# A change to a kernel

A Trainium2 kernel in Tile. Each change is traced through the code before it is run; then its result is given, and at the end why.

## The inputs

From the reference program:

~~~python
D_MODEL = 1024
BATCH = 1
SEQ = 256
DEPTH = 2
DEC_BATCH = 1
DEC_SEQ = 512
PAST_LEN = 128
GRID_W = 64
EPS = 1e-6
SSD_HEADS = 16
SSD_HEAD_DIM = 64
SSD_WIDTH = SSD_HEADS * SSD_HEAD_DIM
SSD_GROUPS = 4
SSD_STATE = 128
SSD_CONV = 5
SSD_CHUNK = 128
SSD_CONV_CH = SSD_WIDTH + 2 * SSD_GROUPS * SSD_STATE
DT_MIN = 0.001
DT_MAX = 0.1
GLA_HEADS = 4
GLA_DK = 64
GLA_DV = 128
GLA_QK_WIDTH = GLA_HEADS * GLA_DK
GLA_WIDTH = GLA_HEADS * GLA_DV
GLA_RANK = 16
GLA_TAU = 16.0
GLA_CHUNK = 64
ATT_HEADS = 8
ATT_KV_HEADS = 2
ATT_HEAD_DIM = 64
ATT_WIDTH = ATT_HEADS * ATT_HEAD_DIM
ATT_KV_WIDTH = ATT_KV_HEADS * ATT_HEAD_DIM
ROPE_THETA = 10000.0
ROPE_N_FREQ = ATT_HEAD_DIM // 4
Q_BLOCK = 128
N_BRANCH = 3
D_FF = -(-8 * D_MODEL // (3 * 256)) * 256
IN_SIZES = (SSD_WIDTH, SSD_CONV_CH, 2 * SSD_HEADS,
            GLA_QK_WIDTH, GLA_QK_WIDTH, GLA_WIDTH, GLA_WIDTH, 2 * GLA_RANK,
            ATT_WIDTH, ATT_KV_WIDTH, ATT_KV_WIDTH,
            N_BRANCH * D_MODEL)
~~~

The reference program's inputs, by name, type and shape:

~~~text
x_prompt: float32 [1, 256, 1024]
x_sample: float32 [1, 512, 1024]
w_in: float32 [2, 1024, 8512]
conv_w: float32 [2, 5, 2048]
conv_b: float32 [2, 2048]
ssd_a_log_f: float32 [2, 16]
ssd_a_log_b: float32 [2, 16]
ssd_dt_bias_f: float32 [2, 16]
ssd_dt_bias_b: float32 [2, 16]
ssd_d: float32 [2, 16]
ssd_norm_w: float32 [2, 1024]
gla_w2_f: float32 [2, 16, 256]
gla_b_f: float32 [2, 256]
gla_w2_b: float32 [2, 16, 256]
gla_b_b: float32 [2, 256]
gla_norm_w: float32 [2, 128]
att_q_norm_w: float32 [2, 64]
att_k_norm_w: float32 [2, 64]
w_br_ssd: float32 [2, 1024, 1024]
w_br_gla: float32 [2, 512, 1024]
w_br_attn: float32 [2, 512, 1024]
w_out: float32 [2, 1024, 1024]
norm1_w: float32 [2, 1024]
norm2_w: float32 [2, 1024]
w_ffn_in: float32 [2, 1024, 5632]
w_ffn_out: float32 [2, 2816, 1024]
final_norm_w: float32 [1024]
~~~

## The kernel

This version passes the check below. Parts that the changes do not touch are left out, as marked.

~~~python
import heapq
from contextlib import contextmanager
import numpy as np
import concourse.bass as bass
import concourse.tile as tile
from concourse import mybir
F32 = mybir.dt.float32
F32R = mybir.dt.float32r
I32 = mybir.dt.int32
AF = mybir.ActivationFunctionType
ALU = mybir.AluOpType
AX = mybir.AxisListType
P = 128
D = 1024
L = 2
TA, TB = 256, 512
T = TA + TB
NT = T // P
HT = T // 2
# ... lines 20 to 26 left out
GRID_W = 64
CW = T + 2
# ... lines 29 to 70 left out
class View:
# ... lines 72 to 79 left out
    def __getitem__(self, idx):
# ... lines 81 to 83 left out
        for i, (n, s) in enumerate(self.dims):
            o = 0 if (i == 0 and self.buf.space in "SP") else 1
            x = idx[i] if i < len(idx) else slice(None)
            if isinstance(x, slice):
                a, b, st = x.indices(n)
# ... lines 89 to 93 left out
    def bitcast(self, dt):
        return self._new(self.dims, self.off, dt, ("bitcast", dt))
    def unsqueeze(self, i):
        d = list(self.dims)
        d.insert(i, (1, 0))
        return self._new(d, self.off, self.dtype, ("unsqueeze", i))
    def to_broadcast(self, shape):
        d = [(n, s if m == n else 0) for n, (m, s) in zip(shape, self.dims)]
        return self._new(d, self.off, self.dtype, ("to_broadcast", list(shape)))
    def rearrange(self, pat, **kw):
        lhs, rhs = (self._parse(x) for x in pat.split("->"))
        size, stride = dict(kw), {}
        for names, (n, s) in zip(lhs, self.dims):
            known = 1
            for x in names:
                known *= size.get(x, 1)
            for x in names:
                size.setdefault(x, n // known)
            for x in reversed(names):
                stride[x] = s
                s *= size[x]
        dims = []
        for names in rhs:
            names = [x for x in names if size[x] != 1] or names[:1]
            n, s = 1, stride[names[-1]]
            for x in reversed(names):
                assert stride[x] == s * n, pat
                n *= size[x]
            dims.append((n, s))
        return self._new(dims, self.off, self.dtype, ("rearrange", pat, kw))
# ... lines 124 to 205 left out
        self.phase, self.name, self.space, self.bufs, self.fifo = phase, name, space, bufs, fifo
# ... lines 207 to 219 left out
class Plan:
# ... lines 221 to 226 left out
    def tile(self, phase, shape, dtype, tag, bufs=1, space="S", fifo=True):
        key = (phase, tag)
        if key not in self.tags:
            self.tags[key] = Tag(phase, tag, space, bufs, fifo)
        t = self.tags[key]
        n = 1
        for x in shape[1:]:
            n *= x
        t.size = max(t.size, n)
        b = Buf(self, space, shape, dtype, t)
        t.queue.append(b)
        return b.view()
# ... lines 239 to 251 left out
        deps, bufs = set(), set()
# ... lines 253 to 279 left out
        op.bufs = [b for b in bufs if b.tag is not None]
# ... lines 281 to 450 left out
    def take(self, op):
        new = [b for b in op.bufs if b.slot is None]
# ... lines 453 to 474 left out
            self.homes[space, kind] = (sbuf if space == "S" else psum).tile([P, n], kind, tag=f"base{kind}",
                                                                            name=f"base_{space}_{len(self.homes)}")
# ... lines 477 to 488 left out
        self.plan, self.phase, self.space, self.bufs, self.fifo = plan, phase, space, bufs, fifo
    def tile(self, shape, dtype, tag, name=None, bufs=None):
        return self.plan.tile(self.phase, shape, dtype, tag, bufs or self.bufs, self.space, self.fifo)
class Builder:
# ... lines 493 to 496 left out
        self.pe, self.act, self.dve, self.pool, self.sp = (
            Proxy(self.plan, e) for e in ("tensor", "scalar", "vector", "gpsimd", "sync"))
    def phase(self):
        self.plan.phases += 1
        self.mp = Pool(self.plan, self.plan.phases)
# ... lines 502 to 518 left out
    def gemm_a(self, units, acts, halves=((0, 1),)):
        ws = [self.early.pop(u) if u in self.early else self.wunit(*u) for u in units]
        ps = self.pg.tile([P, 1024], F32, tag="g")
        kt = len(acts)
        for hs, ks in [(hs, ks) for hs in halves for ks in (range(kt - 1), range(kt - 1, kt))]:
            for wi, ais in ((0, (0, 1)), (1, (0,))):
                for k in ks:
                    w = ws[k // 4][wi][:, (k % 4) * P:(k % 4 + 1) * P]
                    for ai in ais:
                        for h in hs:
# ... lines 529 to 553 left out
    def evac_extra(self, i, t, o):
# ... lines 555 to 558 left out
        else:
            d = self.gin[:, t, 64:128].rearrange("p (x c) -> p x c", x=2)
            self.dve.tensor_scalar(out=d[:, :, 16 * (i - 2):16 * (i - 1)],
                                   in0=o.unsqueeze(1).to_broadcast([P, 2, 16]), scalar1=col, scalar2=None,
                                   op0=ALU.mult)
    def split(self, src, pool, taghi, taglo, wcol=None, lo_engine=None):
        hi = pool[0].tile([P, T], F32R, tag=taghi, name=taghi)
        lo = pool[1].tile([P, T], F32R, tag=taglo, name=taglo)
        if wcol is None:
            self.act.activation(hi, src, AF.Copy)
            (lo_engine or self.lo_eng).tensor_tensor(out=lo, in0=src, in1=hi.bitcast(F32), op=ALU.subtract)
        else:
            self.act.activation(hi, src, AF.Copy, scale=wcol)
            self.dve.scalar_tensor_tensor(out=lo, in0=src, scalar=wcol, in1=hi.bitcast(F32),
                                           op0=ALU.mult, op1=ALU.subtract)
        return hi, lo
    def sumsq(self, src, accs, last, eng=None, which=0):
# ... lines 576 to 579 left out
        elif len(accs) <= which:
            accs.append(self.mp.tile([P, T], F32, tag=f"acc{which}"))
            self.act.activation(accs[which], src, AF.Square)
        else:
            sq = self.ev.tile([P, T], F32, tag="eb")
            self.act.activation(sq, src, AF.Square)
            (eng or self.pool).tensor_tensor(out=accs[which], in0=accs[which], in1=sq, op=ALU.add)
    def rstd(self, accs, nat, pool=None, ts=(0, NT)):
        with self.first():
            a, b = ts
            r = (pool or self.cp).tile([P, (b - a) * P], F32, tag="rstd")
            ps = self.pm.tile([P, 512], F32, tag="ma")
            for t in range(a, b):
                for i, acc in enumerate(accs):
                    self.pe.matmul(ps[:, t:t + 1], lhsT=acc[:, t * P:(t + 1) * P], rhs=self.ones[:, 0:1],
                                   start=(i == 0), stop=(i == len(accs) - 1))
            self.act.activation(nat[:, a:b], ps[:, a:b], AF.Sqrt, scale=1.0 / D, bias=self.eps)
            self.dve.reciprocal(out=nat[:, a:b], in_=nat[:, a:b])
            for c in range(a, b, 4):
                e = min(c + 4, b)
                pb = self.pm.tile([P, 512], F32, tag="mb")
                for t in range(c, e):
                    self.pe.matmul(pb[:, (t - c) * P:(t - c + 1) * P], lhsT=nat[:, t:t + 1].to_broadcast([P, P]),
                                   rhs=self.ident, start=True, stop=True)
                self.dve.tensor_copy(r[:, (c - a) * P:(e - a) * P], pb[:, :(e - c) * P])
        return r
    def new_nat(self):
        return self.cp.tile([P, NT], F32, tag="nat", bufs=2)
    def prm(self, c, n=1):
        return self.prms[self.l][:, c:c + n]
    def run(self):
        tc, nc, plan = self.tc, self.nc, self.plan
        with tc.tile_pool(name="dp", bufs=1, space=bass.MemoryType.DRAM) as dp:
            self.dp = dp
            self.cp = self.wp = self.ev = Pool(plan, 0)
# ... lines 615 to 620 left out
                    tc.tile_pool(name="ps", bufs=1, space=bass.MemoryType.PSUM) as ps:
                plan.emit(tc, sb, ps)
    def record(self):
# ... lines 624 to 626 left out
        acc = []
# ... lines 628 to 630 left out
        for k in range(KD):
            with self.first():
# ... lines 633 to 636 left out
                self.sp.dma_start(x, self.a["xT"][k])
                self.x1.append(self.split(x, (self.op, self.op), "op", "op", wcol=self.prm(C_N1 + k)))
            self.sumsq(x, acc, False, (self.pool, self.dve)[k % 2], k % 2)
        self.xsrc = [self.a["xT"][k] for k in range(KD)]
        self.acc = acc
# ... lines 642 to 644 left out
    def consts(self):
        c = self.cp
        self.ident = c.tile([P, P], F32, tag="ident")
        self.sp.dma_start(self.ident, self.a["ident"])
# ... lines 649 to 653 left out
        self.sp.dma_start(self.gdm, self.a["gdm"])
# ... lines 655 to 658 left out
        gmf = self.ev.tile([P, T], F32, tag="ld")
        self.sp.dma_start(gmf[:, :P], self.a["gmb"])
        self.gmb = c.tile([P, P], I32, tag="gmb")
        self.dve.tensor_copy(self.gmb, gmf[:, :P])
        self.prms = []
        for l in range(L):
            t = c.tile([P, NPRM], F32, tag=f"prm{l}")
            with self.first():
                self.sp.dma_start(t, self.a["prm"][l])
            self.prms.append(t)
    def layer(self, l):
# ... lines 670 to 673 left out
        self.d_gv = dram("d_gv", [2, NT, P, 256])
# ... lines 675 to 678 left out
        self.d_ce = dram("d_ce", [2, 16, NT])
# ... lines 680 to 682 left out
        self.rows = self.cp.tile([P, 144], F32, tag="rows")
        self.sp.dma_start(self.rows, self.a["rows"][l:l + 1, :].to_broadcast([P, 144]))
        rnat = self.new_nat()
        self.rnat = rnat
        self.r1 = self.rstd(self.acc, rnat)
        self.phase()
        self.gla_qk(0)
        self.gin = self.cp.tile([P, NT, P], F32, tag="sn")
        self.pool.memset(self.gin, 0.0)
        self.att_tables()
        kn = self.mp.tile([P, NT, P], F32, tag="kn")
        vn = self.mp.tile([P, NT, P], F32, tag="vn")
        def evac(t, o):
            self.act.activation(kn[:, t, :], o[:, 0:P], AF.Copy, scale=rnat[:, t:t + 1])
            self.act.activation(vn[:, t, :], o[:, P:2 * P], AF.Copy, scale=rnat[:, t:t + 1])
        self.gemm_b(l, "akv", 0, evac)
        kT = self.att_keys(kn)
        self.o_att = []
        for j in range(2):
            q = self.mp.tile([P, NT, 256], F32, tag="q", bufs=2)
            self.gemm_b(l, "aq", j, lambda t, o, q=q: self.act.activation(
                q[:, t, :], o, AF.Copy, scale=rnat[:, t:t + 1]))
            self.att_group(j, q, vn, kT)
        self.gla_v(0)
        self.gate_inputs()
        self.ssd_dt()
        for m in range(1, 4):
            self.gla_qk(m)
        self.gla_v(1)
        for m in range(4):
            ps = self.gemm_in(l, "gog", m)
            with self.first():
                ea = self.ev.tile([P, T], F32, tag="ea", bufs=2)
                self.dve.tensor_tensor(out=ea, in0=ps, in1=self.r1, op=ALU.mult)
                self.act.activation(ea, ea, AF.Silu)
                self.sp.dma_start(self.d_gog[m], ea)
        self.phase()
        self.gla_consts()
        o_gla = []
        for p in range(2):
            o_gla += self.gla_pair(p)
        for m in range(8):
# ... lines 725 to 732 stand in the diff
            for c0 in (0, TA + 2, T + 4):
                self.pool.memset(r[:, c0:c0 + 2], 0.0)
            self.raws.append(r)
        nb = 0
        for g in range(4):
            x = self.ssd_inputs(g)
            self.ssd_group(g, *x)
            for _ in range((1, 3, 2, 2)[g]):
                self.gate_branch("g1", "bg", nb, self.o_gla, self.d_part[nb], self.d_part2[nb])
                nb += 1
        self.phase()
        self.lo_eng = self.dve
        acc = []
        yz = []
        for m in range(8):
            ps = self.gemm_in(l, "z", m)
            ea = self.ev.tile([P, T], F32, tag="ea", bufs=2)
            self.dve.tensor_tensor(out=ea, in0=ps, in1=self.r1, op=ALU.mult)
            self.act.activation(ea, ea, AF.Silu)
            y = self.ev.tile([P, T], F32, tag="ld")
            self.sp.dma_start(y, self.d_y[m])
            self.dve.tensor_tensor(out=ea, in0=ea, in1=y, op=ALU.mult)
            pair = self.mp.tile([P, 2, T], F32R, tag="yz", bufs=8)
            hi, lo = pair[:, 0, :], pair[:, 1, :]
            wc = self.prm(C_SW + m)
            self.act.activation(hi, ea, AF.Copy, scale=wc)
            self.dve.scalar_tensor_tensor(out=lo, in0=ea, scalar=wc, in1=hi.bitcast(F32),
                                           op0=ALU.mult, op1=ALU.subtract)
            yz.append((hi, lo))
            self.sumsq(ea, acc, False)
        rs = self.rstd(acc, self.new_nat(), pool=self.mp)
# ... lines 764 to 766 left out
        acc = []
        x2 = []
        for m in range(8):
            ps = self.gemm_a([(l, "wo", m, 0), (l, "wo", m, 1)], mg)
            x = self.ev.tile([P, T], F32, tag="ld")
            self.sp.dma_start(x, self.xsrc[m])
            self.dve.tensor_tensor(out=x, in0=ps, in1=x, op=ALU.add)
            self.sp.dma_start(self.d_x2[m], x)
            x2.append(self.split(x, (self.op, self.op), "op", "op", wcol=self.prm(C_N2 + m)))
            self.sumsq(x, acc, False)
        r2 = self.rstd(acc, self.new_nat())
# ... lines 778 to 780 left out
        acc = []
        x1 = []
        for ci, (c0, n) in enumerate(FF_CHUNKS):
            hid = []
            for j in range(c0, c0 + n):
                psg = self.gemm_a([(l, "fg", j, 0), (l, "fg", j, 1)], x2)
# ... lines 787 to 789 left out
                psu = self.gemm_a([(l, "fu", j, 0), (l, "fu", j, 1)], x2)
# ... lines 791 to 795 left out
                self.act.activation(hi, ea, AF.Copy)
                self.dve.tensor_tensor(out=lo, in0=ea, in1=hi.bitcast(F32), op=ALU.subtract)
                hid.append((hi, lo))
            for m in range(8):
                us = [(l, "fo", m, c0 // 4 + q) for q in range(-(-n // 4))]
                if last and ci == len(FF_CHUNKS) - 1 and m == 7:
                    self.finish(self.gemm_a(us, hid, ((0,), (1,))), xa, acc)
                    break
                ps = self.gemm_a(us, hid)
                if ci == 0:
                    xa[m] = self.mp.tile([P, T], F32, tag=f"xa{m}")
                    self.sp.dma_start(xa[m], self.d_x2[m])
                self.dve.tensor_tensor(out=xa[m], in0=ps, in1=xa[m], op=ALU.add)
                if ci == len(FF_CHUNKS) - 1:
                    if not last:
                        self.sp.dma_start(self.d_x[m], xa[m])
# ... lines 812 to 814 left out
                        self.sumsq(xa[m], acc, False)
                    else:
                        self.sumsq(xa[m], acc, False)
                        self.act.activation(xa[m], xa[m], AF.Copy, scale=self.prm(C_FN + m))
        self.x1, self.acc = x1, acc
        self.lo_eng = self.pool
        self.xsrc = [self.d_x[m] for m in range(8)]
    def finish(self, ps, xa, acc):
        nat = self.new_nat()
        sq = self.ev.tile([P, T], F32, tag="eb")
        for h in range(2):
            hs = slice(h * HT, (h + 1) * HT)
            self.dve.tensor_tensor(out=xa[7][:, hs], in0=ps[:, hs], in1=xa[7][:, hs], op=ALU.add)
            self.act.activation(sq[:, hs], xa[7][:, hs], AF.Square)
            self.act.activation(xa[7][:, hs], xa[7][:, hs], AF.Copy, scale=self.prm(C_FN + 7))
            rf = self.rstd(acc + [sq], nat, ts=(3 * h, 3 * h + 3))
            for m in range(8):
                eng = self.pool if m in (0, 2, 4) else self.dve
                eng.tensor_tensor(out=xa[m][:, hs], in0=xa[m][:, hs], in1=rf, op=ALU.mult)
                self.sp.dma_start(self.a["yT"][m, :, hs], xa[m][:, hs])
    def gla_qk(self, m):
        ps = self.gemm_in(self.l, "gqk", m)
        with self.first():
# ... lines 838 to 842 left out
            self.sp.dma_start(self.d_gqk[m], ea)
    def gla_v(self, j):
        def evac(t, o):
            ea = self.ev.tile([P, T], F32, tag="ea", bufs=2)
            self.act.activation(ea[:, :256], o, AF.Copy, scale=self.rnat[:, t:t + 1])
            self.sp.dma_start(self.d_gv[j, t], ea[:, :256])
        self.gemm_b(self.l, "gv", j, evac)
    def gate_inputs(self):
        dtg = self.ev.tile([P, T], F32, tag="eb")
        for a, b in ((0, 4), (4, 6)):
            ps = self.pm.tile([P, 512], F32, tag="ma")
            for t in range(a, b):
                self.pe.transpose(ps[:, (t - a) * P:(t - a + 1) * P], self.gin[:, t, :], self.ident)
            self.dve.tensor_copy(dtg[:, a * P:b * P], ps[:, :(b - a) * P])
        self.dtg = dtg
        gh = self.ev.tile([P, T], F32R, tag="ld")
        self.act.activation(gh[64:128], dtg[64:128], AF.Copy)
        self.glr = self.cp.tile([P, T], F32R, tag="glr")
        self.act.activation(self.glr[0:64], dtg[64:128], AF.Copy)
        self.dve.tensor_tensor(out=self.glr[64:128], in0=dtg[64:128], in1=gh[64:128].bitcast(F32), op=ALU.subtract)
    def gate_branch(self, gname, bname, m, acts, part_in, part_out, rs=None):
        l = self.l
        ps = self.gemm_in(l, gname, m)
# ... lines 866 to 872 left out
        with self.first():
            self.dve.tensor_tensor(out=ea, in0=ps2, in1=ea, op=ALU.mult)
            if part_in is not None:
                pi = self.ev.tile([P, T], F32, tag="ld")
                self.sp.dma_start(pi, part_in)
                self.pool.tensor_tensor(out=ea, in0=ea, in1=pi, op=ALU.add)
            if part_out is not None:
                self.sp.dma_start(part_out, ea)
# ... lines 881 to 883 left out
            self.act.activation(hi, ea, AF.Copy)
            self.pool.tensor_tensor(out=lo, in0=ea, in1=hi.bitcast(F32), op=ALU.subtract)
        return hi, lo
    def att_tables(self):
        mp = self.mp
        cs = self.ev.tile([P, 2, 4, 64], F32, tag="ea", bufs=2)
        self.sp.dma_start(cs, self.a["rope"])
        self.rtab = []
        for i in range(2):
            w = self.rows[:, 16 + 64 * i:80 + 64 * i]
            t = mp.tile([P, 2, 4, 64], F32, tag=f"rt{i}")
            self.pool.tensor_tensor(out=t[:, 0], in0=cs[:, 0], in1=w.unsqueeze(1).to_broadcast([P, 4, 64]),
# ... lines 896 to 902 left out
    def qk_rstd(self, src, nh, tag):
        mp = self.mp
        ss = mp.tile([P, NT, nh], F32, tag="ss" + tag, bufs=2)
        for t in range(NT):
            sq = mp.tile([P, 256], F32, tag="qsq", bufs=2)
            self.act.activation(sq[:, :64 * nh], src[:, t, :], AF.Square)
            self.dve.tensor_reduce(out=ss[:, t, :], in_=sq[:, :64 * nh].rearrange("p (h d) -> p h d", d=64),
                                    axis=AX.X, op=ALU.add)
        self.act.activation(ss, ss, AF.Sqrt, scale=1.0 / 64, bias=self.eps)
        self.dve.reciprocal(out=ss, in_=ss)
        return ss
    def rope(self, src, t, nh, r, tab):
        mp = self.mp
# ... lines 916 to 922 left out
        self.dve.tensor_tensor(out=a3, in0=v, in1=r[:, t, :].unsqueeze(2).to_broadcast([P, nh, 64]), op=ALU.mult)
        self.dve.tensor_tensor(out=b3, in0=a3, in1=tab[:, 0, tp].unsqueeze(1).to_broadcast([P, nh, 64]), op=ALU.mult)
# ... lines 925 to 934 left out
        mp = self.mp
# ... lines 936 to 956 left out
        mp = self.mp
# ... lines 958 to 982 left out
    def att_heads(self, t, i, span, nk, j, qT, kT, v2, oh, ol):
        mp = self.mp
# ... lines 985 to 987 left out
        for x in range(2):
# ... lines 989 to 1004 left out
            p3 = pt[:, :nk].rearrange("p (k c) -> p k c", c=P)
# ... lines 1006 to 1023 left out
        mp = self.mp
# ... lines 1025 to 1033 left out
    def log_sig_scan(self, d, p):
        mp = self.mp
        v = mp.tile([P, T], F32, tag="gv")
        for s in range(2):
# ... lines 1038 to 1040 left out
            self.act.activation(v[:, s * HT:(s + 1) * HT], ps[:, :HT], AF.Identity,
                                 bias=self.prm(C_GB + 2 * d + p))
# ... lines 1043 to 1048 left out
        self.act.activation(ln, u, AF.Ln)
        self.dve.scalar_tensor_tensor(out=u, in0=u, scalar=-1.0, in1=e, op0=ALU.add, op1=ALU.subtract)
        self.pool.tensor_tensor(out=ln, in0=ln, in1=u, op=ALU.subtract)
        self.dve.scalar_tensor_tensor(out=v, in0=v, scalar=0.0, in1=ln, op0=ALU.min, op1=ALU.subtract)
        c = mp.tile([P, T], F32, tag="gc")
        for n in range(0, T, 64):
# ... lines 1055 to 1057 left out
            self.dve.tensor_tensor_scan(out=ci, data0=self.ones[:, 0:64], data1=vi, initial=0.0,
                                         op0=ALU.mult, op1=ALU.add)
        return c
    def gla_pair(self, p):
        mp = self.mp
        q = mp.tile([P, T], F32, tag="q")
        self.sp.dma_start(q, self.d_gqk[p])
        k = mp.tile([P, T], F32, tag="k")
        self.sp.dma_start(k, self.d_gqk[2 + p])
        v = mp.tile([P, NT, 256], F32, tag="v")
        self.sp.dma_start(v, self.d_gv[p].rearrange("t p c -> p t c"))
        A = mp.tile([P, NT, 2, P], F32, tag="A")
        o = mp.tile([P, NT, 256], F32, tag="o")
        ss = self.cp.tile([P, NT, 2], F32, tag="oss", bufs=2)
        for d in range(2):
# ... lines 1073 to 1076 left out
            dec = self.cp.tile([P, 30], F32, tag="gdec", bufs=2)
            d12 = dec[:, 0:12]
            self.act.activation(d12, c12[:, :, end], AF.Exp, scale=1.0 / 16)
            d62 = d12.rearrange("p (t x) -> p t x", x=2)
            l62 = c12[:, :, end].rearrange("p (t x) -> p t x", x=2)
            self.dve.tensor_tensor(out=dec[:, 12:18], in0=l62[:, :, 0], in1=l62[:, :, 1], op=ALU.add)
            d128 = dec[:, 18:24]
            self.act.activation(d128, dec[:, 12:18], AF.Exp, scale=1.0 / 16)
            dd = mp.tile([P, T], F32, tag="ge")
            self.pool.tensor_tensor(out=dd.rearrange("p (n c) -> p n c", c=64), in0=c12,
                                    in1=c12[:, :, ref:ref + 1].to_broadcast([P, 12, 64]), op=ALU.subtract)
            eq = mp.tile([P, T], F32, tag="gu")
            self.act.activation(eq, dd, AF.Exp, scale=1.0 / 16)
# ... lines 1090 to 1095 left out
            self.act.activation(ke, dd, AF.Exp, scale=-1.0 / 16)
            self.dve.tensor_tensor(out=ke, in0=ke, in1=k, op=ALU.mult)
            qc = mp.tile([P, T], F32, tag="qc")
            self.act.activation(qc, c, AF.Exp, scale=1.0 / 16)
            self.dve.tensor_tensor(out=qc, in0=qc, in1=q, op=ALU.mult)
            qc4 = qc.rearrange("p (t x c) -> p t x c", x=2, c=64)
            qy = mp.tile([P, NT, 2, 64], F32, tag="qy")
# ... lines 1103 to 1106 left out
            self.pool.tensor_tensor(out=qc4[:, :, snd, :], in0=qc4[:, :, snd, :],
                                    in1=d62[:, :, fst:fst + 1].to_broadcast([P, NT, 64]), op=ALU.mult)
            ku = mp.tile([P, T], F32, tag="ku")
            self.pool.tensor_tensor(out=ku.rearrange("p (n c) -> p n c", c=64), in0=c12,
                                    in1=c12[:, :, end:end + 1].to_broadcast([P, 12, 64]), op=ALU.subtract)
            self.act.activation(ku, ku, AF.Exp, scale=-1.0 / 16)
# ... lines 1113 to 1116 left out
            self.pool.tensor_tensor(out=kz4[:, :, fst, :], in0=ku4[:, :, fst, :],
                                    in1=d62[:, :, snd:snd + 1].to_broadcast([P, NT, 64]), op=ALU.mult)
            self.pool.tensor_copy(kz4[:, :, snd, :], ku4[:, :, snd, :])
            for t0, t1 in SEQS:
                prev = None
                order = range(t0, t1) if d == 0 else range(t1 - 1, t0 - 1, -1)
                for t in order:
# ... lines 1124 to 1130 left out
                    if d == 0:
                        self.dve.tensor_tensor(out=A[:, t], in0=dg,
                                                in1=self.gdm.unsqueeze(1).to_broadcast([P, 2, P]), op=ALU.mult)
                        self.dve.tensor_copy(A[0:64, t, :, 64:128], of[0:64])
                    else:
                        self.dve.copy_predicated(out=A[:, t], mask=self.gmb.unsqueeze(1).to_broadcast([P, 2, P]),
                                                  data=dg)
                        self.dve.tensor_copy(A[64:128, t, :, 0:64], of[64:128])
                    if d == 1 or prev is not None:
                        po = self.pm.tile([P, 512], F32, tag="mb")
                        if prev is not None:
                            self.pe.matmul(po[:, 0:256], lhsT=qc[:, sl], rhs=prev, start=True, stop=(d == 0))
                        if d == 1:
                            for h in range(2):
                                self.pe.matmul(po[:, h * P:(h + 1) * P], lhsT=A[:, t, h, :],
                                                 rhs=v[:, t, h * P:(h + 1) * P], start=(prev is None),
                                                 stop=(prev is None or h == 1))
                        if d == 0:
                            self.act.activation(o[:, t, :], po[:, 0:256], AF.Copy)
                        elif t == t0:
                            self.dve.tensor_copy(o[:, t, :], po[:, 0:256])
                        else:
                            self.dve.tensor_tensor(out=o[:, t, :], in0=po[:, 0:256], in1=o[:, t, :], op=ALU.add)
                    if d == 1:
                        for h in range(2):
                            jk = self.cp.tile([P, P], F32, tag="jk")
                            self.act.activation(jk, o[:, t, h * P:(h + 1) * P], AF.Square,
                                                 accum_out=ss[:, t, h:h + 1])
                    if t != order[-1]:
                        kp = self.pm.tile([P, 512], F32, tag="ma")
                        self.pe.transpose(kp[:, :P], kz[:, sl], self.ident)
                        kn = mp.tile([P, P], F32, tag="kn", bufs=2)
                        self.act.activation(kn, kp[:, :P], AF.Copy)
                        sp = self.pm.tile([P, 512], F32, tag="mb")
                        self.pe.matmul(sp[:, 0:256], lhsT=kn, rhs=v[:, t, :], start=True, stop=True)
                        new = mp.tile([P, 256], F32, tag="st", bufs=2)
                        self.pool.memset(new[0:64, 128:256], 0.0)
                        self.pool.memset(new[64:128, 0:128], 0.0)
                        for h in range(2):
                            r, cc = slice(64 * h, 64 * h + 64), slice(P * h, P * h + P)
                            if prev is None:
                                self.dve.tensor_copy(new[r, cc], sp[r, cc])
                            else:
                                self.dve.scalar_tensor_tensor(out=new[r, cc], in0=prev[r, cc],
                                                               scalar=d128[r, t:t + 1], in1=sp[r, cc],
                                                               op0=ALU.mult, op1=ALU.add)
                        prev = new
        self.act.activation(ss, ss, AF.Sqrt, scale=1.0 / 128, bias=self.eps)
        self.dve.reciprocal(out=ss, in_=ss)
        res = []
        gog = []
        for h in range(2):
            g = mp.tile([P, T], F32, tag=f"og{h}", bufs=2)
            self.sp.dma_start(g, self.d_gog[2 * p + h])
            gog.append(g)
        for t in range(NT):
            o3 = o[:, t, :].rearrange("p (h c) -> p h c", h=2)
            self.dve.tensor_tensor(out=o3, in0=o3, in1=ss[:, t, :].unsqueeze(2).to_broadcast([P, 2, P]), op=ALU.mult)
            ps = self.pm.tile([P, 512], F32, tag="ma")
            for h in range(2):
                self.pe.transpose(ps[:, h * P:(h + 1) * P], o[:, t, h * P:(h + 1) * P], self.ident)
# ... lines 1192 to 1196 left out
    def ssd_dt(self):
        mp = self.mp
# ... lines 1199 to 1203 left out
        u = self.ev.tile([P, T], F32, tag="ld")
        self.pool.memset(s4, 0.0)
        self.dve.tensor_scalar(out=v[r], in0=dtg[r], scalar1=self.prm(C_DTB)[r], scalar2=None, op0=ALU.add)
        self.dve.scalar_tensor_tensor(out=e[r], in0=v[r], scalar=-1.0, in1=v[r], op0=ALU.mult, op1=ALU.min)
        self.act.activation(e[r], e[r], AF.Exp)
        self.pool.tensor_scalar(out=u[r], in0=e[r], scalar1=1.0, scalar2=None, op0=ALU.add)
        self.act.activation(s4[r], u[r], AF.Ln)
        self.dve.scalar_tensor_tensor(out=u[r], in0=u[r], scalar=-1.0, in1=e[r], op0=ALU.add, op1=ALU.subtract)
        self.pool.tensor_tensor(out=s4[r], in0=s4[r], in1=u[r], op=ALU.subtract)
        self.dve.scalar_tensor_tensor(out=s4[r], in0=v[r], scalar=0.0, in1=s4[r], op0=ALU.max, op1=ALU.add)
        na = mp.tile([P, 1], F32, tag="na")
        self.act.activation(na[r], self.prm(C_AL)[r], AF.Exp)
        self.dve.tensor_scalar(out=v[r], in0=s4[r], scalar1=na[r], scalar2=-1.0, op0=ALU.mult, op1=ALU.mult)
        for t in range(NT):
            z = slice(t * P, (t + 1) * P)
            self.dve.tensor_tensor_scan(out=s4[64:80, z], data0=self.ones[0:16, :], data1=v[0:16, z], initial=0.0,
                                         op0=ALU.mult, op1=ALU.add)
            self.dve.tensor_tensor_scan(out=s4[96:112, z][:, ::-1], data0=self.ones[32:48, :],
                                         data1=v[32:48, z][:, ::-1], initial=0.0, op0=ALU.mult, op1=ALU.add)
        s43 = s4.rearrange("p (t c) -> p t c", c=P)
        self.sp.dma_start(self.d_cs[0], s4[64:80])
        self.sp.dma_start(self.d_cs[1], s4[96:112])
        self.sp.dma_start(self.d_ce[0], s43[64:80, :, 127])
        self.sp.dma_start(self.d_ce[1], s43[96:112, :, 0])
        ce = mp.tile([P, 2, 16, NT], F32, tag="ce")
        self.sp.dma_start(ce.rearrange("p d h t -> p (d h t)"),
                          self.d_ce.rearrange("d h t -> (d h t)").unsqueeze(0).to_broadcast([P, 192]))
        sn = self.cp.tile([P, NT, P], F32, tag="sn")
        for a, b in ((0, 4), (4, 6)):
            ps = self.pm.tile([P, 512], F32, tag="ma")
            for t in range(a, b):
                self.pe.transpose(ps[:, (t - a) * P:(t - a + 1) * P], s4[:, t * P:(t + 1) * P], self.ident)
            self.dve.tensor_copy(sn[:, a:b, :].rearrange("p t c -> p (t c)"), ps[:, :(b - a) * P])
        self.dtn = sn[:, :, 0:64].rearrange("p t (d x) -> p t d x", d=2)[:, :, :, 0:16]
        self.csn = sn[:, :, 64:128].rearrange("p t (d x) -> p t d x", d=2)[:, :, :, 0:16]
        self.ecs = self.cp.tile([P, NT, 2, 16], F32, tag="ecs")
        self.fac = self.cp.tile([P, NT, 2, 16], F32, tag="fac")
        self.dec = self.cp.tile([P, NT, 2, 16], F32, tag="dec")
        cev = ce.rearrange("p d h t -> p t d h")
        self.act.activation(self.ecs, self.csn, AF.Exp)
        self.act.activation(self.dec, cev, AF.Exp)
# ... lines 1245 to 1250 stand in the diff
        return slice(o, o + P)
# ... lines 1252 to 1258 stand in the diff
            ps = self.gemm_in(self.l, "xbc", m)
            raw = self.raws[m % 2]
            self.dve.tensor_tensor(out=raw[:, 2:2 + TA], in0=ps[:, 0:TA], in1=self.r1[:, 0:TA], op=ALU.mult)
            self.dve.tensor_tensor(out=raw[:, TA + 4:T + 4], in0=ps[:, TA:T], in1=self.r1[:, TA:T], op=ALU.mult)
            acc = mp.tile([P, CW], F32, tag=("cx", "cx", "cB", "cC")[i], bufs=(1, 1, 1, 2)[i])
            self.act.activation(acc, raw[:, 0:CW], AF.Identity, scale=self.prm(C_CW + 5 * m),
                                 bias=self.prm(C_CB + m))
            for k in range(1, 5):
                self.dve.scalar_tensor_tensor(out=acc, in0=raw[:, k:k + CW], scalar=self.prm(C_CW + 5 * m + k),
                                               in1=acc, op0=ALU.mult, op1=ALU.add)
            self.act.activation(acc, acc, AF.Silu)
            if i < 3:
                for a, b in ((0, 3), (3, 6)):
                    pt = self.pm.tile([P, 512], F32, tag="ma")
                    for t in range(a, b):
# ... lines 1274 to 1320 stand in the diff
            pb = {t1 - 1: None}
            for t in range(t1 - 1, t0, -1):
# ... lines 1323 to 1366 stand in the diff
                        out=yt[:, ds_], in0=p4[:, ds_],
                        in1=self.ecs[:, t, ds_, hs].unsqueeze(3).to_broadcast([P, len(here), 4, 64]), op=ALU.mult)
                    for d in here:
                        self.pool.tensor_tensor(out=y0, in0=y0, in1=yt[:, d], op=ALU.add)
                py = self.pm.tile([P, 512], F32, tag="mb")
                for h in range(4):
                    self.pe.matmul(py[:, 64 * h:64 * h + 64], lhsT=W[:, h], rhs=xn[:, t, 64 * h:64 * h + 64],
                                     start=True, stop=True)
                self.dve.tensor_tensor(out=y0, in0=py[:, 0:256].rearrange("p (h c) -> p h c", h=4), in1=y0,
                                        op=ALU.add)
                yp = self.pm.tile([P, 512], F32, tag="mb")
                y2 = y0.rearrange("p h c -> p (h c)")
                for i in range(2):
                    self.pe.transpose(yp[:, i * P:(i + 1) * P], y2[:, i * P:(i + 1) * P], self.ident)
                yT = mp.tile([P, 2, P], F32, tag="yT", bufs=2)
                self.act.activation(yT.rearrange("p i c -> p (i c)"), yp[:, 0:256], AF.Copy)
                self.sp.dma_start(self.d_y[2 * g:2 * g + 2, :, t * P:(t + 1) * P].rearrange("i p c -> p i c"), yT)
                if t < t1 - 1:
                    pf = self.ssd_state(g, 0, t, xn, bn, pf)
def _rope_tables():
    rows = TB // GRID_W
    f = np.float32
    row = np.repeat(np.arange(rows, dtype=f), GRID_W)
    col = np.tile(np.arange(GRID_W, dtype=f), rows)
    inv = (f(10000.0) ** (-np.arange(16, dtype=f) / f(16))).astype(f)
    ang = np.stack([row[:, None] * inv, col[:, None] * inv], axis=1)
    cos, sin = np.cos(ang).astype(f), np.sin(ang).astype(f)
    c = np.stack([cos, cos], axis=2).reshape(4, P, 64)
    s = np.stack([-sin, sin], axis=2).reshape(4, P, 64)
    return np.ascontiguousarray(np.stack([c, s], 0).transpose(2, 0, 1, 3))
def _shape_consts():
    f = np.float32
    s, c = np.arange(P)[:, None], np.arange(P)[None, :]
    mul = np.stack([(c >= s), (c <= s)], 1).astype(f)
# ... lines 1401 to 1403 left out
    return dict(ident=np.eye(P, dtype=f), mUL=mul, gdm=gdm.astype(f), gmb=gmb, rope=_rope_tables())
def _layout(inp):
# ... lines 1406 to 1412 left out
    rows = np.zeros((L, 144), f)
# ... lines 1414 to 1419 left out
    for l in range(L):
        z, xbc, dt, gq, gk, gv, gog, glr, aq, ak, av, gates = np.split(i["w_in"][l], cuts, axis=1)
        extra = np.split(np.concatenate([dt, glr], 1), 4, axis=1)
# ... lines 1423 to 1453 left out
        rows[l, 0:16] = i["ssd_d"][l]
        rows[l, 16:80] = i["att_q_norm_w"][l]
        rows[l, 80:144] = i["att_k_norm_w"][l]
# ... lines 1457 to 1459 left out
    out.update(wts=wts, prm=prm, rows=rows, w2=w2, **_shape_consts())
# ... lines 1461 to 1476 left out
~~~

## The check

Each version is built for the chip and then run in the instruction-level simulator with its race detector on. The run must end, and the outputs must be finite and agree with the reference within bounds. A version can fail by a data race, a semaphore race, a deadlock, NaN or inf, wrong values, a read of memory that it has not written, or a refusal by the build. The simulator fills memory that was never written with NaN and refuses most reads of bytes that still belong to an earlier tile. Tile gives a tile its slot at its first write; tiles of one tag take their slots in the order in which the code first writes them, while other ready work may be reordered; a deadlock over slots is found when the kernel is built. The race detector takes semaphore waits and drains, with what follows from them, as order. Queue order serves between TensorE's matmuls and transposes, except in the row-tile case below; on another engine it does not order a compute instruction's write after an earlier compute instruction's read, whatever the distance. It also counts as data races, when nothing orders them, two engines on one PSUM bank and 32-partition quadrant, reads included; two matmuls from different row tiles of one tiling mode into one bank and quadrant; and two Pool instructions in which different Q7 cores both read or both write the same 16 partitions, the cores being counted from each operand's start partition. A wait on an engine's compute instruction covers its earlier compute instructions. Most reads of SBUF or PSUM bytes last written under another tensor's name are refused, padding included.

## Change 1, to the kernel above

~~~diff
--- before.py
+++ after.py
@@ -725,8 +725,10 @@
             self.gate_branch("g2", "ba", m, self.o_att, None, self.d_part[m])
         self.o_gla = [self.split(o, (self.op, self.op), "op", "op") for o in o_gla]
         self.phase()
-        self.mul_ = self.mp.tile([P, 2, P], F32, tag="mul")
-        self.sp.dma_start(self.mul_, self.a["mUL"])
+        upper = self.mp.tile([P, P], F32, tag="mul")
+        self.sp.dma_start(upper, self.a["mUL"][:, 0, :])
+        self.below = self.mp.tile([P, P], I32, tag="below")
+        self.dve.tensor_scalar(out=self.below, in0=upper, scalar1=-1.0, scalar2=1.0, op0=ALU.mult, op1=ALU.add)
         self.raws = []
         for i in range(2):
             r = self.mp.tile([P, T + 6], F32, tag=f"raw{i}")
@@ -1245,6 +1247,11 @@
         self.dve.tensor_tensor(out=self.fac, in0=cev, in1=self.csn, op=ALU.subtract)
         self.act.activation(self.fac, self.fac, AF.Exp)
         self.dve.tensor_tensor(out=self.fac, in0=self.fac, in1=self.dtn, op=ALU.mult)
+        ld = mp.tile([P, NT, 2, 16], F32, tag="lnd")
+        self.dve.tensor_scalar(out=ld, in0=self.dtn, scalar1=2.0 ** -60, scalar2=None, op0=ALU.max)
+        self.act.activation(ld, ld, AF.Ln)
+        self.lds = self.csn
+        self.dve.tensor_tensor(out=self.lds, in0=ld, in1=self.csn, op=ALU.subtract)
     @staticmethod
     def toff(t):
         o = t * P + (2 if t >= 2 else 0)
@@ -1252,7 +1259,7 @@
     def ssd_inputs(self, g):
         mp = self.mp
         xn = mp.tile([P, NT, 256], F32, tag="xn")
-        bn = mp.tile([P, 2, NT, P], F32R, tag="bn")
+        bn = mp.tile([P, NT, P], F32, tag="bn")
         res = []
         for i in range(4):
             m = 4 * g + i
@@ -1274,47 +1281,31 @@
                         tr = self.pe.transpose(pt[:, (t - a) * P:(t - a + 1) * P], acc[:, self.toff(t)], self.ident)
                         if t == a:
                             self.plan.reserve(tr, xn if i < 2 else bn)
-                    dst = xn[:, a:b, i * P:(i + 1) * P] if i < 2 else bn[:, 0, a:b, :]
+                    dst = xn[:, a:b, i * P:(i + 1) * P] if i < 2 else bn[:, a:b, :]
                     p3 = pt[:, :(b - a) * P].rearrange("p (t c) -> p t c", c=P)
                     self.act.activation(dst, p3, AF.Copy)
-                    if i == 2:
-                        self.dve.tensor_tensor(out=bn[:, 1, a:b, :], in0=p3, in1=dst.bitcast(F32), op=ALU.subtract)
             if i >= 2:
                 res.append(acc)
-        c2 = mp.tile([P, 2, CW], F32R, tag="c2")
-        self.act.activation(c2[:, 0, :], acc, AF.Copy)
-        self.dve.tensor_tensor(out=c2[:, 1, :], in0=acc, in1=c2[:, 0, :].bitcast(F32), op=ALU.subtract)
-        return xn, bn, res[0], res[1], c2
-    def three(self, o, lhs, rhs):
-        for n, (a, b) in enumerate(((0, 0), (0, 1), (1, 0))):
-            self.pe.matmul(o, lhsT=lhs(a), rhs=rhs(b), start=(n == 0), stop=(n == 2))
+        return xn, bn, res[0], res[1]
     def ssd_state(self, g, d, t, xn, bn, prev):
         mp = self.mp
         hs = slice(4 * g, 4 * g + 4)
-        xs = mp.tile([P, 4, 64], F32, tag="xs", bufs=2)
+        xs = mp.tile([P, 4, 64], F32, tag="xs", bufs=3)
         x3 = xn[:, t, :].rearrange("p (h c) -> p h c", h=4)
         self.pool.tensor_tensor(out=xs, in0=x3, in1=self.fac[:, t, d, hs].unsqueeze(2).to_broadcast([P, 4, 64]),
                                 op=ALU.mult)
-        x2 = [mp.tile([P, 256], F32R, tag="x2" + "hl"[i], bufs=2 - i) for i in range(2)]
-        xf = xs.rearrange("p h c -> p (h c)")
-        self.act.activation(x2[0], xf, AF.Copy)
-        self.dve.tensor_tensor(out=x2[1], in0=xf, in1=x2[0].bitcast(F32), op=ALU.subtract)
         ps = self.pm.tile([P, 512], F32, tag="mb")
-        self.three(ps[:, 0:256], lambda a: bn[:, a, t, :], lambda b: x2[b])
-        new = mp.tile([P, 4, 64], F32, tag=f"sst{d}", bufs=2)
+        self.pe.matmul(ps[:, 0:256], lhsT=bn[:, t, :], rhs=xs.rearrange("p h c -> p (h c)"), start=True, stop=True)
+        new = mp.tile([P, 4, 64], F32, tag=f"sst{d}", bufs=(2, 4)[d])
         p3 = ps[:, 0:256].rearrange("p (h c) -> p h c", h=4)
         if prev is None:
             self.act.activation(new, p3, AF.Copy)
         else:
-            self.pool.tensor_tensor(out=new, in0=prev[0], in1=self.dec[:, t, d, hs].unsqueeze(2).to_broadcast([P, 4, 64]),
+            self.pool.tensor_tensor(out=new, in0=prev, in1=self.dec[:, t, d, hs].unsqueeze(2).to_broadcast([P, 4, 64]),
                                     op=ALU.mult)
             self.dve.tensor_tensor(out=new, in0=p3, in1=new, op=ALU.add)
-        n2 = [mp.tile([P, 256], F32R, tag=f"sn{d}" + "hl"[i], bufs=(2, 3)[d]) for i in range(2)]
-        nf = new.rearrange("p h c -> p (h c)")
-        self.act.activation(n2[0], nf, AF.Copy)
-        self.dve.tensor_tensor(out=n2[1], in0=nf, in1=n2[0].bitcast(F32), op=ALU.subtract)
-        return new, n2
-    def ssd_group(self, g, xn, bn, bT, cT, c2):
+        return new
+    def ssd_group(self, g, xn, bn, bT, cT):
         mp = self.mp
         hs = slice(4 * g, 4 * g + 4)
         for t0, t1 in SEQS:
@@ -1323,44 +1314,36 @@
                 pb[t - 1] = self.ssd_state(g, 1, t, xn, bn, pb[t])
             pf = None
             for t in range(t0, t1):
-                R = mp.tile([P, 2, 4, P], F32, tag="R", bufs=2)
+                R = mp.tile([P, 2, 4, P], F32, tag="R", bufs=3)
                 for d in range(2):
                     self.sp.dma_start(R[:, d], self.d_cs[d, hs, t * P:(t + 1) * P].unsqueeze(0)
                                       .to_broadcast([P, 4, P]))
+                self.dve.tensor_tensor(out=R, in0=R, in1=self.lds[:, t, :, hs].unsqueeze(3).to_broadcast([P, 2, 4, P]),
+                                 op=ALU.add)
+                self.dve.copy_predicated(out=R[:, 0], mask=self.below.unsqueeze(1).to_broadcast([P, 4, P]),
+                                         data=R[:, 1])
+                self.act.activation(R[:, 0], R[:, 0], AF.Exp)
                 ps = self.pm.tile([P, 512], F32, tag="ma")
                 self.pe.matmul(ps[:, :P], lhsT=bT[:, self.toff(t)], rhs=cT[:, self.toff(t)], start=True, stop=True)
-                S = mp.tile([P, 2, P], F32, tag="S", bufs=2)
-                self.dve.tensor_tensor(out=S, in0=ps[:, :P].unsqueeze(1).to_broadcast([P, 2, P]), in1=self.mul_,
-                                        op=ALU.mult)
-                self.pool.tensor_tensor(out=R[:, 0], in0=R[:, 0],
-                                        in1=self.csn[:, t, 0, hs].unsqueeze(2).to_broadcast([P, 4, P]),
-                                        op=ALU.subtract)
-                for h in range(4):
-                    self.dve.scalar_tensor_tensor(out=R[:, 0, h], in0=R[:, 1, h],
-                                                   scalar=self.csn[:, t, 1, 4 * g + h:4 * g + h + 1],
-                                                   in1=R[:, 0, h], op0=ALU.subtract, op1=ALU.min)
-                self.act.activation(R[:, 0], R[:, 0], AF.Exp)
+                jk = self.cp.tile([P, P], F32, tag="jk")
+                sd = mp.tile([P, 5], F32, tag="sd", bufs=2)
+                self.dve.tensor_tensor(out=jk, in0=ps[:, :P], in1=self.ident, op=ALU.mult)
+                self.dve.tensor_reduce(out=sd[:, 4:5], in_=jk, axis=AX.X, op=ALU.add)
+                self.dve.scalar_tensor_tensor(out=sd[:, 0:4], in0=self.dtn[:, t, 1, hs], scalar=sd[:, 4:5],
+                                              in1=self.rows[:, hs], op0=ALU.mult, op1=ALU.add)
                 W = mp.tile([P, 4, P], F32, tag="W", bufs=2)
-                self.pool.tensor_tensor(out=W, in0=S[:, 1].unsqueeze(1).to_broadcast([P, 4, P]),
-                                        in1=self.dtn[:, t, 1, hs].unsqueeze(2).to_broadcast([P, 4, P]), op=ALU.mult)
-                for h in range(4):
-                    self.dve.scalar_tensor_tensor(out=W[:, h], in0=S[:, 0],
-                                                   scalar=self.dtn[:, t, 0, 4 * g + h:4 * g + h + 1],
-                                                   in1=W[:, h], op0=ALU.mult, op1=ALU.add)
-                self.dve.tensor_tensor(out=W, in0=W, in1=R[:, 0], op=ALU.mult)
-                yt = mp.tile([P, 2, 4, 64], F32, tag="yt", bufs=2)
+                self.dve.tensor_tensor(out=W, in0=ps[:, :P].unsqueeze(1).to_broadcast([P, 4, P]), in1=R[:, 0],
+                                       op=ALU.mult)
                 x3 = xn[:, t, :].rearrange("p (h c) -> p h c", h=4)
                 y0 = mp.tile([P, 4, 64], F32, tag="y0", bufs=2)
-                self.pool.tensor_tensor(out=y0, in0=x3,
-                                        in1=self.rows[:, hs].unsqueeze(2).to_broadcast([P, 4, 64]),
-                                        op=ALU.mult)
+                self.pool.tensor_tensor(out=y0, in0=x3, in1=sd[:, 0:4].unsqueeze(2).to_broadcast([P, 4, 64]), op=ALU.mult)
                 here = [d for d, pv in enumerate((pf, pb[t])) if pv is not None]
                 if here:
+                    yt = mp.tile([P, 2, 4, 64], F32, tag="yt", bufs=2)
                     pa = self.pm.tile([P, 512], F32, tag="ma")
                     for d in here:
-                        st = (pf, pb[t])[d][1]
-                        self.three(pa[:, 256 * d:256 * d + 256], lambda a: c2[:, a, self.toff(t)],
-                                   lambda b, st=st: st[b])
+                        self.pe.matmul(pa[:, 256 * d:256 * d + 256], lhsT=cT[:, self.toff(t)],
+                                       rhs=(pf, pb[t])[d].rearrange("p h c -> p (h c)"), start=True, stop=True)
                     ds_ = slice(here[0], here[-1] + 1)
                     p4 = pa.rearrange("p (d h c) -> p d h c", d=2, h=4)
                     self.dve.tensor_tensor(
~~~

### Trace

1. Inventory, in diff order.
 - Layer setup: `mul_` [P,2,P] is replaced by `upper` [P,P] F32 (tag "mul") and `self.below` [P,P] I32 (tag "below").
 - `ssd_dt`: `ld` [P,6,2,16] (tag "lnd") is new, and `self.lds` aliases `self.csn` and overwrites it.
 - `ssd_inputs`: `bn` goes from F32R [P,2,6,P] to F32 [P,6,P]. `c2` and its writers go, and four values are returned.
 - `ssd_state`: the hi/lo splits go, one F32 matmul uses PSUM tag "mb", "xs" has 3 buffers, and "sst1" has 4.
 - `ssd_group`: "R" has 3 buffers, with an add, a predicated copy and an Exp. `jk` and `sd` [P,5] are new. `W` reads PSUM directly, `yt` moves under `if here`, and the state product is one matmul per direction.

2. Is the mask right? `mul = np.stack([(c >= s), (c <= s)], 1)` has shape [128,2,128], so `[:, 0, :]` is 1 where c >= s. `scalar1=-1.0, scalar2=1.0` with mult then add gives 1 for c < s and 0 otherwise. Both values are exact in I32. The DMA fills all of `upper` and the DVE fills all of `below` before use. The old `gmb` is also an I32 mask, broadcast over a middle dimension. The new [P,4,P] broadcast has the same form with count 4.

3. Does overwriting `csn` lose a value still wanted? `ecs` reads it (`self.act.activation(self.ecs, self.csn, AF.Exp)`), and `fac` reads it in its subtract. Both are written earlier in the code, so the new write follows them as a tracked write after read. In `ssd_group` the removed lines were the csn readers, and the new one reads `self.lds`. The transposes of `s4` and the DMAs to `d_cs` read `s4`, not `sn`. `dtn` occupies columns 0:16 and 32:48 of each 128, and `csn` occupies 64:80 and 96:112, so they are disjoint. The in-place subtract uses one identical pattern for in1 and out. This closes.

4. Can Ln produce an infinity? `scalar1=2.0 ** -60 ... op0=ALU.max` bounds the input below, so Ln stays near -41.6 or above. `ld` is wholly written by the `tensor_scalar` before ACT reads it. The 4-D shape matches the `fac` instructions just above.

5. The algebra, with s as partition and c as column.
 - Old W was G[s,c]·exp(min of both directions)·((c>=s)dt0[s] + (c<=s)dt1[s]).
 - After the new add, R[:,0] = cs0[c] - cs0[s] + ln dt0[s], and R[:,1] is the same for direction 1.
 - The predicated copy takes direction 1 where c < s. Exp gives dt0·decay for c >= s and dt1·decay for c < s.
 - Trip s=5, c=9: the old forward mask gave dt0·exp(cs0[9]-cs0[5]), and the new value is the same. Trip s=9, c=5 gives the dt1 term.
 - Trip s=c=7: old dt0+dt1, new dt0 only. Is the diagonal dt1 lost?
 - `jk` = G·ident, its row sum is G[s,s], and `sd[:, 0:4]` = dt1·G[s,s] + D. `y0 = x3 * sd` therefore adds dt1·G[s,s]·x[s] and D·x[s]. The missing term is restored exactly once.

6. Could the unselected half overflow in Exp? Direction 0 for c < s is a positive difference and may be large. `copy_predicated` replaces exactly those cells before `self.act.activation(R[:, 0], R[:, 0], AF.Exp)`, and R[:,1] never enters Exp. Selected entries are at most about ln dt plus rounding. Both halves of R are filled by the two DMAs, d=0 and d=1, before the add. The extra rounding from adding ln dt to a cumulative sum is of the order of the rounding already there.

7. Operands.
 - The add's in1 is partition plus (2, 4, 128 with step 0), the form that the `ecs` multiply already uses.
 - `W` has one PSUM input and one SBUF input, as does `jk`, which keeps within the one-PSUM-tensor rule of the Trainium skill's PSUM page.
 - The Pool line for `y0` reads `xn` and `sd`, both SBUF.
 - `sd[:, 4:5]` is a [P,1] F32 scalar, written by the preceding reduce. The Trainium skill's VectorE page warns that such a read needs a wait on the same engine, and the dependency is a plain tile write and read for Tile to guard. `sd[:, 0:4]` does not overlap it.
 - All SBUF inputs start at partition 0.

8. Matmuls. `bn` is now F32 with F32 `xs`; `cT` is F32 with an F32 state. No mixed dtype remains. Single products with `start=True, stop=True` replace three-term groups, so F32 replaces the hi/lo approximation. In `pa`, direction 0 writes columns 0:256 and direction 1 writes 256:512. The second start clears bits but not data, and neither group accumulates further. `ds_` spans only the directions present, so at t=0 with `here=[1]` only 256:512 is read.

9. Slots for the states. For the sequence t=0..1, one state of "sst1" is made, pb[0]. For t=2..5 there are three: pb[4], pb[3], pb[2]. Four buffers hold all four. For the next group, pb[0] takes a slot whose readers were all written earlier. "sst0" has two: at t the new state is written while `prev` is read, and the one before that has finished. At t=5 no forward state is made.

10. Other slots. Does holding "ma" until `W` close a cycle? `ps` waits for R's DMAs, the add, the copy and Exp, none of which takes a PSUM slot. `W(t)` waits for a W slot, released by `py(t-2)`, which stands earlier in the code. `pa(t)` stands after `ps(t)` in the code, and waits for `pf` from t-1. `jk` is released by the reduce two lines on. The PSUM buffer counts are on lines left out. Still, the release of `ps(t)` depends on `W(t)`, which does not need `pa`.

11. Names and callers. `self.ssd_group(g, *x)` passes four values, matching the new signature. `prev` is a view now, and `in0=prev` fits. `self.plan.reserve(tr, xn if i < 2 else bn)` still receives a view. No printed line uses `three`, `mul_` or `c2` afterwards.

12. Space. Per partition the group phase loses `c2` (6160 bytes), half of `bn` (3072), the x2 tiles (3072), the split states (10240) and S (2048). It gains R 4096, xs 1024 and sst1 2048. The F32 part alone grows while F32R shrinks, and how the two homes share space is on lines left out. `lnd` adds 768 bytes to the earlier phase. The total cannot be formed.

13. Weighing: no fault follows from the printed lines. The riskiest new access is the write of `lds` over `csn`, closed by `ecs` and `fac` being its only other readers and standing earlier. The diagonal term is closed by `sd`. What remains open is the unprinted allocation of F32 and F32R space. The forecast is that the run ends with matching values.

Verdict before the run: it passes the check (chance of passing: 80 in 100).

### Result

The version passed the check. It also gave the right result on a Trainium2 chip.

## Why change 1 passed

A near version produced NaN or inf:

~~~text
NonfiniteError: dt.float32@cell3_5_4142_set+768:[[1552, 128], [1, 128]]_acted has 492 nonfinite elements, 3.0029296875%
~~~

From that version to this one:

~~~diff
--- before.py
+++ after.py
@@ -1319,10 +1319,9 @@
                     self.sp.dma_start(R[:, d], self.d_cs[d, hs, t * P:(t + 1) * P].unsqueeze(0)
                                       .to_broadcast([P, 4, P]))
-                for d in range(2):
-                    for h in range(4):
-                        self.act.activation(R[:, d, h], R[:, d, h], AF.Exp,
-                                            bias=self.lds[:, t, d, 4 * g + h:4 * g + h + 1])
+                self.dve.tensor_tensor(out=R, in0=R, in1=self.lds[:, t, :, hs].unsqueeze(3).to_broadcast([P, 2, 4, P]),
+                                 op=ALU.add)
                 self.dve.copy_predicated(out=R[:, 0], mask=self.below.unsqueeze(1).to_broadcast([P, 4, P]),
                                          data=R[:, 1])
+                self.act.activation(R[:, 0], R[:, 0], AF.Exp)
                 ps = self.pm.tile([P, 512], F32, tag="ma")
                 self.pe.matmul(ps[:, :P], lhsT=bT[:, self.toff(t)], rhs=cT[:, self.toff(t)], start=True, stop=True)
~~~

The pass hangs on where the exponential stands. `cs0` sums non-positive terms, since `v` is `s4` times `exp` times -1. For c < s the direction-0 entry `cs0[c] - cs0[s]` is therefore positive and can be large; direction 1 has the same problem on the opposite side.

This version adds `self.lds` to both halves, replaces the c < s cells of `R[:, 0]` through `copy_predicated` with `mask=self.below`, and only then runs `self.act.activation(R[:, 0], R[:, 0], AF.Exp)`. Only decaying exponents reach ACT.

The near version ran `AF.Exp` with `bias=self.lds[...]` on each `R[:, d, h]` before the selection, so unselected cells overflowed. Its message reports a [128, 128] result ending in `_acted` with 492 nonfinite elements. 492 of 16384 is 3.0029%, and the shape is that of one such `R[:, d, h]`. The message names no source line, so that match is likely rather than stated. The later copy would discard the bad cells, but the check rejects NaN or inf on the way. That rule comes from the check and the message.

The diagonal, where the mask keeps only the dt0 term, is restored by `sd[:, 0:4]`, built from `self.dtn[:, t, 1, hs]` and the row sum of `jk`.

The trace in hindsight. The forecast was right. Step 6 decided it: it asked whether the unselected half could overflow and closed it on the copy before Exp, which is exactly what the near version lacks. Step 5 closed the other real risk, the diagonal.

Step 10, "`jk` is released by the reduce two lines on": the reduce is the statement right after the write of `jk`. That the reduce releases `jk` stands. The byte counts of step 12 recompute correctly, though its list omits the two `sd` buffers, 40 bytes.

Steps 10 and 12 left PSUM buffer counts and shared F32/F32R space open because those lines are not printed; the pass settles that it builds and fits. The chip run gave the right result too.

To carry over. When a masked selection replaces a min that bounded an exponent, check that the selection comes before the Exp, since a check on intermediates rejects overflow even in cells discarded later. Also check that a term both old masks counted on the diagonal is added back once.
